# A change to a kernel

A Trainium2 kernel in Tile for eight cores. Each change is traced through the code before it is run; then its result is given, and at the end why.

## The inputs

From the reference program:

~~~python
D_MODEL = 1024
BATCH = 1
SEQ = 1024
DEPTH = 1
EPS = 1e-6
SSM_WIDTH = 512
SSM_GROUP = 16
SSM_GROUPS = SSM_WIDTH // SSM_GROUP
SSM_STATE = 64
DT_MIN = 1e-3
DT_MAX = 1e-1
NSA_HEADS = 8
NSA_KV_HEADS = 2
GQA_RATIO = NSA_HEADS // NSA_KV_HEADS
HEAD_DIM = 64
NSA_WIDTH = NSA_HEADS * HEAD_DIM
KV_WIDTH = NSA_KV_HEADS * HEAD_DIM
CMP_LEN = 32
CMP_STRIDE = 16
CMP_HIDDEN = 256
SLC_LEN = 64
N_SEL = 16
N_LOCAL = 2
WINDOW = 512
Q_BLOCK = 128
BIG = 1e4
REL_BUCKETS = 32
REL_MAX_DIST = 128
D_FF = -(-8 * D_MODEL // (3 * 256)) * 256
IN_SIZES = [SSM_WIDTH, NSA_WIDTH] + [KV_WIDTH] * 6 + [3 * NSA_HEADS, 2 * D_MODEL]
IN_COLS = sum(IN_SIZES)
IN_SPLITS = [int(v) for v in np.cumsum(IN_SIZES)[:-1]]
kernel_name = "hybrid_s5_nsa_gated_block"
~~~

The reference program's inputs, by name, type and shape, before any split over the cores:

~~~text
x: bfloat16 [1, 1024, 1024]
norm_mix_g: bfloat16 [1, 1024]
w_in: bfloat16 [1, 1024, 3864]
ssm_a_re: bfloat16 [1, 32, 64]
ssm_a_im: bfloat16 [1, 32, 64]
ssm_log_dt: bfloat16 [1, 32]
ssm_b_re: bfloat16 [1, 32, 64, 16]
ssm_b_im: bfloat16 [1, 32, 64, 16]
ssm_c_re: bfloat16 [1, 32, 16, 64]
ssm_c_im: bfloat16 [1, 32, 16, 64]
ssm_d: bfloat16 [1, 512]
ssm_w_glu: bfloat16 [1, 512, 512]
w_up_ssm: bfloat16 [1, 512, 1024]
cmp_pos_k: bfloat16 [1, 32, 64]
cmp_pos_v: bfloat16 [1, 32, 64]
cmp_w1_k: bfloat16 [1, 2048, 256]
cmp_w2_k: bfloat16 [1, 256, 64]
cmp_w1_v: bfloat16 [1, 2048, 256]
cmp_w2_v: bfloat16 [1, 256, 64]
rel_bias: bfloat16 [32, 8]
w_up_nsa: bfloat16 [1, 512, 1024]
w_out: bfloat16 [1, 1024, 1024]
norm_ffn_g: bfloat16 [1, 1024]
w_ffn_gate: bfloat16 [1, 1024, 2816]
w_ffn_up: bfloat16 [1, 1024, 2816]
w_ffn_down: bfloat16 [1, 2816, 1024]
norm_final_g: bfloat16 [1024]
~~~

## The kernel

This version passes the check below. Parts that the changes do not touch are left out, as marked.

~~~python
import math
import numpy as np
import ml_dtypes
import concourse.bass as bass
from concourse import mybir, replica_groups
from concourse.replica_groups import PhysicalAddress
BF = mybir.dt.bfloat16
F32 = mybir.dt.float32
AF = mybir.ActivationFunctionType
OP = mybir.AluOpType
AX = mybir.AxisListType
NEG = -1e30
TWO_PI = 2.0 * math.pi
MAGIC = 12582912.0
EPS = 1e-6
GROUPS = [list(range(8))]
SBUF_BYTES = 207 * 1024
S5_BYTES = 52 * 1024
def input_shard_spec():
    a = ("core_a", "core_b", "hbm")
    return {
        "x": (None, a, None),
# ... lines 23 to 37 left out
def _bucket(d):
    n = np.maximum(d, 0)
    nf = np.maximum(n, 1).astype(np.float32)
    large = 16 + (np.log(nf / np.float32(16)) / np.float32(math.log(128 / 16)) * np.float32(16)).astype(np.int32)
    large = np.minimum(large, 31)
    return np.where(n < 16, n, large)
def _onehot(d):
    oh = np.zeros((33, d.size), np.float32)
    b = _bucket(d)
    ok = d >= 0
    oh[b[ok], np.nonzero(ok)[0]] += 1.0
    oh[31, ok] -= 1.0
    oh[32, ~ok] = 1.0
    return oh
def _bf(a):
    return np.ascontiguousarray(a).astype(ml_dtypes.bfloat16)
def kernel(tc, ins, outs):
    nc = tc.nc
    V, S, P, T, D = nc.vector, nc.scalar, nc.gpsimd, nc.tensor, nc.sync
# ... lines 57 to 83 left out
    with (
        tc.sbuf_pool(name="all", bufs=1) as kp,
        tc.tile_pool(name="dram", bufs=1, space=bass.MemoryType.DRAM) as dp,
        tc.psum_pool(name="psb", bufs=2) as pb,
        tc.psum_pool(name="pss", bufs=4) as pss,
    ):
        def big(nm):
            return pb.tile([128, 1024], F32, name=nm, tag="big")
        def sm(nm, dt=F32):
            return pss.tile([128, 512 if dt == F32 else 1024], dt, name=nm, tag="sm")
        plan = {"phase": 0.0, "s5": 0.0}
        arenas = {"main": (0, SBUF_BYTES - S5_BYTES, []), "s5": (SBUF_BYTES - S5_BYTES, SBUF_BYTES, [])}
        def room(shape, dt, arena="main"):
            lo_, hi_, tiles = arenas[arena]
            n = int(np.prod(shape[1:])) * (4 if dt == F32 else 2)
            n = (n + 31) // 32 * 32
            at = lo_
            for lo, hi in sorted((o, o + s_) for o, s_, e_ in tiles if e_ >= plan["s5" if arena == "s5" else "phase"]) + [(hi_, hi_)]:
                if lo - at >= n:
                    return at, n
                at = max(at, hi)
            return None, n
        def sb(shape, dt, nm, end=9, arena="main"):
            off, n = room(shape, dt, arena)
            assert off is not None, (nm, n, plan["phase"])
            arenas[arena][2].append((off, n, end))
            return kp.tile(shape, dt, name=nm, offset=off, tag="at_" + nm, bufs=1)
        def phase(p):
            plan["phase"] = p
# ... lines 113 to 120 left out
        with tc.collective(replica_groups=GROUPS, shared_outs=[t_[:] for t_ in (kk, vv, qq, uq, hg, z, oall)], sems=7) as cc:
            sems = list(cc.sems)
            def exchange(dst, src, **pattern):
                sem = sems.pop(0)
                inc = cc.remote_dma_broadcast_einops(dst, src, remote_sem=sem, **pattern)
                cc.wait_inc(sem, inc, acquire=[dst])
            def a2a(dst, src, pattern):
                exchange(dst, src, rearrange=pattern)
# ... lines 129 to 131 left out
            def bulk(out, in_, depth=2, after=None):
                d_ = D.dma_start(out=out, in_=in_)
                if after is not None:
                    tc.add_manual_dep(d_.ins, after.ins.name, mybir.DependencyInfo(mybir.DependencyClass.Sync, mybir.DependencyReason.DATA), reason="bulk start")
                if len(chain) >= depth:
                    tc.add_manual_dep(d_.ins, chain[-depth].ins.name, mybir.DependencyInfo(mybir.DependencyClass.Sync, mybir.DependencyReason.DATA), reason="bulk chain")
                chain.append(d_)
# ... lines 139 to 154 left out
            CC = sb([64, 256], BF, "CC", 3.9)
# ... lines 156 to 212 left out
            def rstd_of(src, nm, junk):
                ss = sb([128, 1], F32, "ss_" + nm)
                S.activation(junk, src, AF.Square, accum_out=ss[:])
                ms = sb([128, 1], F32, "ms_" + nm)
                V.tensor_scalar(ms[:], ss[:], 1.0 / 1024, EPS, OP.mult, OP.add)
                r = sb([128, 1], F32, "r_" + nm)
                P.tensor_tensor(r[:], ms[:], mhalf[:], OP.pow)
                return r
# ... lines 221 to 233 left out
            d_gs = nc.inline_tensor(np.concatenate([np.tile(np.array([[1.0, 0.0]], np.float32), (4 * 128, 1)),
                                                    np.tile(np.array([[0.0, 1.0]], np.float32), (4 * 128, 1))]), name="c_gsel")
# ... lines 236 to 241 left out
            def load_gu(c):
                w_ = 384 if c < 3 else 256
                t_ = sb([128, 2, 8, w_], BF, "wgu%d" % c, 9, arena="s5")
                wgu.append(t_)
                for e, v_ in enumerate((wgr, wur)):
                    bulk(t_[:, e], v_[:, :, 384 * c:384 * c + w_])
            def load_d(c):
                n = 4 if c < 2 else 3
                t_ = sb([128, n, 1024], BF, "wd%d" % c, 9, arena="s5" if c == 0 else "main")
                wdt.append(t_)
                for e in range(0, n, 2):
                    f = min(e + 2, n)
                    bulk(t_[:, e:f], wdr[:, 4 * c + e:4 * c + f])
            def sf(shape, nm, dt=F32):
                return sb(shape, dt, nm, 4, arena="s5")
            s5v = {}
            def s5_setup():
                are, aim = lam[:, 0:4], lam[:, 4:8]
                sh3 = [128, 4, 16]
                def rnd(dst, src, E=V):
                    k_ = sf(list(dst.shape), "rk%d" % rnd.n)
                    rnd.n += 1
                    E.tensor_scalar(k_[:], src, MAGIC, None, OP.add)
                    E.tensor_scalar(k_[:], k_[:], MAGIC, None, OP.subtract)
                    E.tensor_tensor(dst, src, k_[:], OP.subtract)
# ... lines 267 to 311 left out
                R_ = sf(sh3, "R_", BF)
                I_ = sf(sh3, "I_", BF)
# ... lines 314 to 323 left out
                def cplx(nm, i0, n, a_, b_2, op, E):
                    o = sf([128, 4, n, 16], nm, BF)
                    sh = [128, 4, n, 16]
                    u1, u2 = (c_[:, 0:64 * n].rearrange("p (g n c) -> p g n c", g=4, n=n) for c_ in cpl[E])
                    E.tensor_tensor(u1, R_[:, :, i0:i0 + n].unsqueeze(3).to_broadcast(sh), a_[:].unsqueeze(2).to_broadcast(sh), OP.mult)
                    E.tensor_tensor(u2, I_[:, :, i0:i0 + n].unsqueeze(3).to_broadcast(sh), b_2[:].unsqueeze(2).to_broadcast(sh), OP.mult)
                    E.tensor_tensor(o[:], u1, u2, op)
                    return o
# ... lines 332 to 364 left out
                CB = cplx("CB", 8, 8, Cb, Ca, OP.subtract, P)
                yield
                PB = cplx("PB", 7, 8, bs, bx, OP.add, V)
                PBx = cplx("PBx", 7, 8, bx, bs, OP.subtract, P)
                CA = cplx("CA", 0, 16, Ca, Cb, OP.add, P)
# ... lines 370 to 380 left out
                PT = sf([128, 8, 128], "PT", BF)
# ... lines 382 to 393 left out
                MT = sf([128, 4, 128], "MT", BF)
# ... lines 395 to 397 left out
            def s5_run():
                uqf = uq[:].rearrange("p r t -> p (r t)")
                uqs = uqf.rearrange("p (j s) -> p s j", s=8)
                psU = sm("ps_U")
                for g in range(4):
                    for b in range(8):
                        T.matmul(psU[:, 128 * g:128 * g + 128], wselt[:, g, 112 - 16 * b:240 - 16 * b], uqs[:, 7 - b],
                                 start=(b == 0), stop=(b == 7))
                U = sf([128, 4, 128], "U", BF)
                S.copy(U[:].rearrange("p g j -> p (g j)"), psU[:])
                yield
                PT, rho, CA, CB, cosT, sinT = (s5v[n] for n in ("PT", "rho", "CA", "CB", "cosT", "sinT"))
                psX0 = sm("ps_X0")
                psX1 = sm("ps_X1")
                for g in range(4):
                    T.matmul(psX0[:, 128 * g:128 * g + 128], PT[:, g], U[:, g], start=True, stop=True)
                for g in range(4):
                    T.matmul(psX1[:, 128 * g:128 * g + 128], PT[:, 4 + g], U[:, g], start=True, stop=True)
                W1 = sf([128, 512], "W1")
                W2 = sf([128, 512], "W2")
                V.tensor_tensor(W1[:], cosT, psX0[:], OP.mult)
                V.tensor_tensor(W2[:], sinT, psX1[:], OP.mult)
                yield
                V.tensor_tensor(W1[:], W1[:], W2[:], OP.subtract)
                G = sf([128, 512], "G")
                V.tensor_tensor_scan(G[:], rho[:].rearrange("p g j -> p (g j)"), W1[:], 0.0, OP.mult, OP.add)
                Gv = G[:].rearrange("p (g j) -> p g j", g=4)
                P.tensor_tensor(Gc[:, :, 1:129], Gv, cosT.rearrange("p (g j) -> p g j", g=4), OP.mult)
                P.tensor_tensor(Gs[:, :, 1:129], Gv, sinT.rearrange("p (g j) -> p g j", g=4), OP.mult)
                yield
                psY = sm("ps_Y")
                for g in range(4):
                    o = psY[:, 128 * g:128 * g + 128]
                    T.matmul(o, U[:, g], s5v["MT"][:, g], start=True, stop=False)
                    T.matmul(o, Gc[:, g, 0:128], CA[:, g, 8:16].rearrange("p n c -> p (n c)"), start=False, stop=False)
                    T.matmul(o, Gs[:, g, 0:128], CB[:, g].rearrange("p n c -> p (n c)"), start=False, stop=True)
                y32 = W2
                S.copy(y32[:], psY[:])
                yield
                y2 = W1
                P.tensor_tensor(y2[:], y32[:], y32[:], OP.mult)
                P.tensor_scalar(y2[:], y2[:], 0.044715, 1.0, OP.mult, OP.add)
                P.tensor_tensor(y2[:], y2[:], y32[:], OP.mult)
                yield
                S.activation(y2[:], y2[:], AF.Tanh, scale=math.sqrt(2.0 / math.pi))
                V.tensor_scalar(y32[:], y32[:], 0.5, None, OP.mult)
                yield
                zsend = sb([128, 8, 64], BF, "zsend", 4, arena="s5")
                for g in range(4):
                    V.scalar_tensor_tensor(zsend[:, :, 16 * g:16 * g + 16], y2[:, 128 * g:128 * g + 128].rearrange("p (t c) -> p t c", t=8), 1.0,
                                           y32[:, 128 * g:128 * g + 128].rearrange("p (t c) -> p t c", t=8), OP.add, OP.mult)
                a2a(z[:], zsend[:], "R (S j) t f -> S (j t) R f")
                plan["s5"] = 4.5
                for c in range(4):
                    load_gu(c)
                load_d(0)
            setup = s5_setup()
            def step(n, gen=setup):
                for _ in range(n):
                    next(gen, None)
# ... lines 458 to 513 left out
            drow = dp.tile([1, 752], BF, name="drow")
# ... lines 515 to 520 left out
            def q_mm(ks):
                for k in ks:
                    for hl in range(2):
                        T.matmul(pq[:], (hhi, hlo)[hl][:, k], wq[:, k], start=(hl == 0 and k == 0), stop=(hl == 1 and k == 7))
# ... lines 525 to 574 left out
            a2a(uq[:], usend[:], "R p S f -> S p R f")
            step(1)
            wbr = []
            for t in range(4):
                t_ = sb([128, 8, 512], BF, "wbr%d" % t, 4)
                for h in range(2):
                    bulk(t_[:, 4 * h:4 * h + 4], wr[:, 4 * h:4 * h + 4, 1816 + 512 * t:1816 + 512 * t + 512], after=u_last if t == 0 else None)
                wbr.append(t_)
            psp_ = sm("ps_pos", BF)
            T.transpose(psp_[:, 0:32], post[:], ident[0:32, 0:32])
            posT = sb([128, 32], BF, "posT", 2)
            V.tensor_copy(posT[:], psp_[:, 0:32])
            phase(1)
            r05 = sb([128, 1], F32, "r05")
            V.tensor_scalar(r05[:], r1[:], 0.5, None, OP.mult)
            gT = sb([128, 4, 512], BF, "gT", 5)
            gat = sb([128, 8, 3], F32, "gat", 4)
            S.activation(gat[:, :, 2:3], vv[:, :, 128:129], AF.Tanh, scale=0.5)
            S.activation(gat[:, :, 0:2], vv[:, :, 129:131], AF.Tanh, scale=0.5)
            V.tensor_scalar(gat[:], gat[:], 0.5, 0.5, OP.mult, OP.add)
            osend = sb([128, 8, 64], BF, "osend", 4)
            sums = sb([128, 8, 3], F32, "sums", 4)
            mx = sb([128, 8, 3], F32, "mx", 4)
            obuf = sb([128, 8, 192], F32, "obuf", 4)
            eP = [sb([128, 1024], BF, "eP%d" % b, 4) for b in range(3)]
            pTs = [sb([128, 1024], BF, "pTs%d" % b, 4) for b in range(3)]
            eC = sb([128, 8, 64], BF, "eC", 4)
            pCT = sb([128, 4, 128], BF, "pCT", 4)
            st = {}
            phase(2.5)
            wglu = sb([128, 4, 512], BF, "wglu", 5)
            bulk(wglu[:], ins["ssm_w_glu"][0].rearrange("(k p) n -> p k n", p=128))
            wus = sb([128, 4, 1024], BF, "wus", 5)
            wun = sb([128, 4, 1024], BF, "wun", 5)
            wout = sb([128, 8, 1024], BF, "wout", 5)
            for t_, nm, n in ((wus, "w_up_ssm", 4), (wun, "w_up_nsa", 4), (wout, "w_out", 8)):
                v_ = ins[nm][0].rearrange("(k p) n -> p k n", p=128)
                for k in range(0, n, 2):
                    bulk(t_[:, k:k + 2], v_[:, k:k + 2])
            def scores(ps, i, t, j0):
                first, second = [], []
                for b0 in range(j0, i + 1, 4):
                    b1 = min(b0 + 4, i + 1)
                    o = ps[:, 128 * (b0 - j0):128 * (b1 - j0)]
                    first.append((o, qq[:, i], kk[:, b0:b1, t], True, False))
                    for j in range(b0, b1):
                        oj = ps[:, 128 * (j - j0):128 * (j - j0) + 128]
                        if j == i - 1 and j + 1 < b1:
                            first.append((ps[:, 128 * (j - j0):128 * (j - j0) + 256], jmat, hk[:, 0:256], False, False))
                        elif j == i - 1:
                            first.append((oj, jmat, hk[:, 0:128], False, False))
                        elif j == i and j == b0:
                            first.append((oj, jmat, hk[:, 128:256], False, False))
                        if t == 1 and i - j == 4:
                            first.append((oj, jmat, h4, False, False))
                    second.append((o, qsw[:, i], kk[:, b0:b1, t], False, True))
                for o_, a, b, st_, sp_ in first + second:
                    T.matmul(o_, a, b, start=st_, stop=sp_, skip_group_check=True)
            def stage1(u, i, t):
                j0 = 0 if t == 0 else max(0, i - 4)
                n = i + 1 - j0
                ps = big("pS")
                scores(ps, i, t, j0)
                V.tensor_reduce(mx[:, i, t:t + 1], ps[:, 0:128 * n], axis=AX.X, op=OP.max, negate=True)
                st[u] = (ps, j0, n)
            def exps(u, i, t):
                ps, j0, n = st[u]
                S.activation(eP[u % 3][:, 0:128 * n], ps[:, 0:128 * n], AF.Exp, bias=mx[:, i, t:t + 1], accum_out=sums[:, i, t:t + 1])
            def flip(u, i, t):
                ps, j0, n = st[u]
                pt = sm("pT", BF)
                for e in range(n):
                    T.transpose(pt[:, 128 * e:128 * e + 128], eP[u % 3][:, 128 * e:128 * e + 128], ident)
                (S.copy if t == 0 else V.tensor_copy)(pTs[u % 3][:, 0:128 * n], pt[:, 0:128 * n])
            def pv(u, i, t):
                ps, j0, n = st.pop(u)
                if t == 0:
                    st[i, "o"] = sm("pO")
                pO = st[i, "o"]
                for e in range(n):
                    T.matmul(pO[:, 64 * t:64 * t + 64], pTs[u % 3][:, 128 * e:128 * e + 128], vv[:, j0 + e, 64 * t:64 * t + 64], start=(e == 0), stop=(e == n - 1))
                if t == 1:
                    S.copy(obuf[:, i, 0:128], pO[:, 0:128])
            def combine(i0):
                sl = sums[:, i0:i0 + 4]
                V.tensor_scalar(sl, sl, 1e-30, None, OP.max)
                V.reciprocal(sl, sl)
                V.tensor_tensor(sl, sl, gat[:, i0:i0 + 4], OP.mult)
                ob = obuf[:, i0:i0 + 4].rearrange("p i (t c) -> p i t c", t=3)
                V.tensor_tensor(ob, ob, sl.unsqueeze(3).to_broadcast([128, 4, 3, 64]), OP.mult)
                V.tensor_tensor(ob[:, :, 0], ob[:, :, 0], ob[:, :, 1], OP.add)
                V.tensor_tensor(osend[:, i0:i0 + 4], ob[:, :, 0], ob[:, :, 2], OP.add)
            def compress():
                psh = sm("ps_hb")
                for l in range(32):
                    T.matmul(psh[:, 0:1], w1bd[:, l], posT[:, l:l + 1], start=(l == 0), stop=(l == 31))
                yield
                hb = sb([128, 1], F32, "hb", 4)
                V.tensor_copy(hb[:], psh[:, 0:1])
                psc = sm("ps_c")
                for l in range(32):
                    T.matmul(psc[:, 64 * (l // 16):64 * (l // 16) + 64], w1bd[:, l], kk[:, :, 2, l % 16:128:16], start=(l % 16 == 0), stop=(l % 16 == 15))
                yield
                hx1 = sb([128, 64], F32, "hx1", 4)
                S.activation(hx1[:], psc[:, 0:64], AF.Identity, bias=hb[:])
                V.tensor_tensor(hx[:, 0:63], psc[:, 65:128], hx1[:, 0:63], OP.add)
                hy = sb([128, 64], F32, "hy", 4)
                V.tensor_tensor(hy[:], hx[:], hx[:], OP.mult)
                V.tensor_scalar(hy[:], hy[:], 0.044715, 1.0, OP.mult, OP.add)
                V.tensor_tensor(hy[:], hy[:], hx[:], OP.mult)
                S.activation(hy[:], hy[:], AF.Tanh, scale=math.sqrt(2.0 / math.pi))
                yield
                V.tensor_scalar(hx[:], hx[:], 0.5, None, OP.mult)
                hs = sb([128, 64], BF, "hs", 4)
                V.scalar_tensor_tensor(hs[:], hy[:], 1.0, hx[:], OP.add, OP.mult)
                exchange(hg[:], hs[:], repeat="R p f -> S p R f")
                yield
                for g in range(2):
                    P.tensor_scalar(w2m[0:64, 4 * g:4 * g + 4, 0:64], w2r[0:64], gsel[0:64, g:g + 1], None, OP.mult)
                    P.tensor_scalar(w2m[0:64, 4 * g:4 * g + 4, 64:128], w2r[0:64], gsel[0:64, g:g + 1], None, OP.mult)
                    P.tensor_scalar(w2m[64:128, 4 * g:4 * g + 4, 128:192], w2r[64:128], gsel[64:128, g:g + 1], None, OP.mult)
                yield
            def cmp_branch():
                yield from compress()
                hgd = sb([128, 8, 2, 64], BF, "hgd", 4)
                V.tensor_copy(hgd[:], hg[:].unsqueeze(2).to_broadcast([128, 8, 2, 64]))
                psk2 = sm("ps_kc")
                for r in range(8):
                    T.matmul(psk2[:, 0:64], w2m[:, r, 0:128], hg[:, r], start=(r == 0), stop=(r == 7))
                for r in range(8):
                    T.matmul(psk2[:, 64:128], hgd[:, r].rearrange("p a n -> p (a n)"), w2m[:, r, 128:192], start=(r == 0), stop=(r == 7))
                kch = sb([128, 64], BF, "kch", 4)
                V.tensor_copy(kch[:, 0:63], psk2[:, 0:63])
                V.tensor_copy(kct[0:64, 0:63], kch[0:64, 0:63])
                V.tensor_tensor(kct[64:128, 0:63], psk2[64:128, 0:63], kch[64:128, 0:63], OP.subtract)
                V.tensor_copy(vct[0:64, 0], psk2[0:64, 64:128])
                V.tensor_copy(vct[64:128, 1], psk2[64:128, 64:128])
                yield
                pc = sm("pC")
                for i in range(8):
                    o = pc[:, 64 * i:64 * i + 64]
                    T.matmul(o, qq[:, i], kct[:], start=True, stop=False)
                    T.matmul(o, qsw[:, i], kct[:], start=False, stop=False)
                    T.matmul(o, fz[:], selc[:, 56 - 8 * i:120 - 8 * i], start=False, stop=True)
                V.tensor_reduce(mx[:, :, 2], pc[:].rearrange("p (i n) -> p i n", i=8), axis=AX.X, op=OP.max, negate=True)
                V.tensor_scalar(mx[:, :, 2], mx[:, :, 2], 1e20, None, OP.min)
                for i in range(8):
                    S.activation(eC[:, i], pc[:, 64 * i:64 * i + 64], AF.Exp, bias=mx[:, i, 2:3], accum_out=sums[:, i, 2:3])
                yield
                ptc = sm("pTc", BF)
                for i in range(4):
                    T.transpose(ptc[:, 128 * i:128 * i + 128], eC[:, 2 * i:2 * i + 2].rearrange("p a n -> p (a n)"), ident)
                V.tensor_copy(pCT[:].rearrange("p a n -> p (a n)"), ptc[:, 0:512])
                yield
                poc = sm("pOc")
                for i in range(8):
                    T.matmul(poc[:, 64 * i:64 * i + 64], pCT[:, i // 2], vct[:, i % 2], start=True, stop=True)
                S.copy(obuf[:, :, 128:192], poc[:].rearrange("p (i c) -> p i c", i=8))
                yield
            def tok_t(src, nm):
                p_ = sm("pt_" + nm, BF)
                o = sb([128, 4, 128], BF, nm, 9)
                for k in range(4):
                    T.transpose(p_[:, 128 * k:128 * k + 128], src[:, 128 * k:128 * k + 128], ident)
                V.tensor_copy(o[:].rearrange("p k t -> p (k t)"), p_[:, 0:512])
                return o
            ztl = {}
            def z_tail():
                zT = tok_t(z[:].rearrange("p r f -> p (r f)"), "zT")
                pgl = sm("pgl")
                for m in range(4):
                    for k in range(4):
                        T.matmul(pgl[:, 128 * m:128 * m + 128], wglu[:, k, 128 * m:128 * m + 128], zT[:, k], start=(k == 0), stop=(k == 3))
                gl = sb([128, 512], BF, "gl", 9)
                S.activation(gl[:], pgl[:], AF.Tanh, scale=0.5)
                yield
                z2 = sb([128, 4, 128], BF, "z2", 9)
                V.scalar_tensor_tensor(z2[:].rearrange("p k t -> p (k t)"), gl[:], 1.0, zT[:].rearrange("p k t -> p (k t)"), OP.add, OP.mult)
                yield
                ta = sb([128, 2, 512], F32, "ta", 9)
                tb_ = sb([128, 2, 512], F32, "tb_", 9)
                tt = sb([128, 2, 512], BF, "tt", 9)
                for n in range(2):
                    pa = sm("pa")
                    for k in range(4):
                        T.matmul(pa[:], z2[:, k], wus[:, k, 512 * n:512 * n + 512], start=(k == 0), stop=(k == 3))
                    V.scalar_tensor_tensor(ta[:, n], gT[:, n], 1.0, pa[:], OP.add, OP.mult)
                    yield
                ztl.update(ta=ta, tb_=tb_, tt=tt)
            def gates():
                for qd in range(4):
                    pg = sm("pg")
                    for h in range(2):
                        for k in range(4 * h, 4 * h + 4):
                            T.matmul(pg[:], hhi[:, k], wbr[qd][:, k], start=(k == 0), stop=(k == 7))
                        if h == 1:
                            S.activation(gT[:, qd], pg[:], AF.Tanh, scale=r05[:])
                        yield
            units = [(i, t) for i in range(7, -1, -1) for t in range(2)]
            gens = {"s": setup, "r": s5_run(), "c": cmp_branch(), "g": gates(), "z": z_tail()}
            plan_it = ['s r', 's c', 'r c', 'r c', 's r', 'c r', 'r', 'r', 'r c', '', 'c g', 'c g', 'c g z', 'c z g', 'z g', 'z g', 'z g', 'z g']
            nu = len(units)
            for u in range(nu + 2):
                if u < nu:
                    stage1(u, *units[u])
                if 0 <= u - 1 < nu:
                    flip(u - 1, *units[u - 1])
                if u < nu:
                    exps(u, *units[u])
                if u >= 2:
                    pv(u - 2, *units[u - 2])
                for g in plan_it[u].replace(" ", ""):
                    next(gens[g], None)
                if u == 14:
                    combine(4)
            combine(0)
            a2a(oall[:], osend[:], "R p S f -> S p R f")
            for g in 'zzz':
                next(gens[g], None)
            phase(4.5)
            load_d(1)
            load_d(2)
            gffn = sb([128, 8], BF, "gffn")
            D.dma_start(out=gffn[:], in_=ins["norm_ffn_g"][0].rearrange("(p k) -> p k", k=8))
            gfin = sb([128, 1024], BF, "gfin", 9)
            D.dma_start(out=gfin[:], in_=bass.AP(ins["norm_final_g"], 0, [[0, 128], [1, 1024]]))
            hTx = sb([128, 8, 128], BF, "hTx")
            part = sb([128, 1024], BF, "part")
            fin = [sb([128, 1024], BF, "fin%d" % r) for r in range(7)]
            for t_ in fin:
                P.memset(t_[:], 0.0)
            order.__exit__(None, None, None)
        phase(5)
        with tc.collective(replica_groups=GROUPS, shared_outs=[hTx[:], part[:]] + [t_[:] for t_ in fin], sems=9) as c2:
            oT = tok_t(oall[:].rearrange("p r f -> p (r f)"), "oT")
            ta, tb_, tt = (ztl[n] for n in ("ta", "tb_", "tt"))
            tT = sb([128, 8, 128], BF, "tT", 9)
            for n in range(2):
                pn = sm("pn")
                for k in range(4):
                    T.matmul(pn[:], oT[:, k], wun[:, k, 512 * n:512 * n + 512], start=(k == 0), stop=(k == 3))
                V.scalar_tensor_tensor(tb_[:, n], gT[:, 2 + n], 1.0, pn[:], OP.add, OP.mult)
                V.scalar_tensor_tensor(tt[:, n], ta[:, n], 0.5, tb_[:, n], OP.mult, OP.add)
                ptt = sm("ptt", BF)
                for k in range(4):
                    T.transpose(ptt[:, 128 * k:128 * k + 128], tt[:, n, 128 * k:128 * k + 128], ident)
                S.copy(tT[:, 4 * n:4 * n + 4].rearrange("p k t -> p (k t)"), ptt[:, 0:512])
            pw = big("pw")
            x1 = sb([128, 1024], F32, "x1", 9)
            for n in range(2):
                for k in range(8):
                    T.matmul(pw[:, 512 * n:512 * n + 512], tT[:, k], wout[:, k, 512 * n:512 * n + 512], start=(k == 0), stop=(k == 7))
                V.scalar_tensor_tensor(x1[:, 512 * n:512 * n + 512], pw[:, 512 * n:512 * n + 512], 0.5, x[:, 512 * n:512 * n + 512], OP.mult, OP.add)
            r2 = rstd_of(x1[:], "ffn", xn[:])
            h2 = sb([128, 1024], BF, "h2", 9)
            V.tensor_scalar(h2[:], x1[:], r2[:], None, OP.mult)
            h2v = h2[:].rearrange("t (p k) -> t k p", k=8)
            hT2 = sb([128, 8, 128], BF, "hT2", 9)
            ps2 = sm("ps_h2", BF)
            ps2v = ps2[:].rearrange("p (k t) -> p k t", k=8)
            for k in range(8):
                T.transpose(ps2v[:, k], h2v[:, k], ident)
            for hh in range(2):
                V.tensor_tensor(hT2[:, 4 * hh:4 * hh + 4], ps2v[:, 4 * hh:4 * hh + 4],
                                gffn[:, 4 * hh:4 * hh + 4].unsqueeze(2).to_broadcast([128, 4, 128]), OP.mult)
            def to_peer(dst, src, sem):
                for arm in tc.SwitchCoreId([mybir.EngineType.Pool], n=128):
                    to = replica_groups.get_hbm_peer(arm.pa)
                    c2.remote_dma(dst, src, remote_sem=c2.sems[sem], pid=to.peer_pid, routing_id=to.peer_routing_id, dma_engine_mask=to.peer_dma_mask)
                c2.wait_inc(c2.sems[sem], 16, acquire=[dst])
            to_peer(hTx[:], hT2[:], 0)
            act = [sb([128, 11, 128], BF, "act%d" % b, 9) for b in range(2)]
            def gate_up(src, dst):
                for m0 in range(0, 11, 2):
                    nb = min(2, 11 - m0)
                    pf = sm("pf")
                    for e in range(2):
                        for b in range(nb):
                            m = m0 + b
                            for k in range(8):
                                T.matmul(pf[:, 256 * e + 128 * b:256 * e + 128 * b + 128], wgu[m // 3][:, e, k, 128 * (m % 3):128 * (m % 3) + 128], src[:, k],
                                         start=(k == 0), stop=(k == 7))
                    w_ = 128 * nb
                    tg = tgs[(m0 // 2) % 2]
                    t2 = t2s[(m0 // 2) % 2]
                    S.activation(tg[:, 0:w_], pf[:, 0:w_], AF.Tanh, scale=0.5)
                    V.scalar_tensor_tensor(t2[:, 0:w_], tg[:, 0:w_], 1.0, pf[:, 0:w_], OP.add, OP.mult)
                    V.tensor_tensor(dst[:, m0:m0 + nb].rearrange("p m t -> p (m t)"), t2[:, 0:w_], pf[:, 256:256 + w_], OP.mult)
            def down(a_):
                pd = [sm("pd%d" % n) for n in range(2)]
                for n in range(2):
                    for m in range(11):
                        T.matmul(pd[n][:], a_[:, m], wdt[m // 4][:, m % 4, 512 * n:512 * n + 512], start=(m == 0), stop=(m == 10))
                return pd
            tgs = [sb([128, 256], F32, "tg%d" % b) for b in range(2)]
            t2s = [sb([128, 256], F32, "t2_%d" % b) for b in range(2)]
            gate_up(hT2, act[0])
            gate_up(hTx, act[1])
            pdx = down(act[1])
            psend = sb([128, 1024], BF, "psend")
            S.activation(psend[:, 0:512], pdx[0][:], AF.Copy, scale=0.5)
            V.tensor_scalar(psend[:, 512:1024], pdx[1][:], 0.5, None, OP.mult)
            to_peer(part[:], psend[:], 1)
            pd = down(act[0])
            x2 = sb([128, 1024], F32, "x2", 9)
            ss3 = sb([128, 2], F32, "ss3")
            xg = sb([128, 1024], F32, "xg", 9)
            for n in range(2):
                h_ = slice(512 * n, 512 * n + 512)
                V.tensor_tensor(x1[:, h_], x1[:, h_], part[:, h_], OP.add)
            for n in range(2):
                h_ = slice(512 * n, 512 * n + 512)
                V.scalar_tensor_tensor(x2[:, h_], pd[n][:], 0.5, x1[:, h_], OP.mult, OP.add)
                S.activation(xn[:, h_], x2[:, h_], AF.Square, accum_out=ss3[:, n:n + 1])
            ms3 = sb([128, 1], F32, "ms3")
            V.tensor_scalar(ms3[:], ss3[:, 0:1], ss3[:, 1:2], None, OP.add)
            V.tensor_scalar(ms3[:], ms3[:], 1.0 / 1024, EPS, OP.mult, OP.add)
            r3 = sb([128, 1], F32, "r3")
            P.tensor_tensor(r3[:], ms3[:], mhalf[:], OP.pow)
            V.tensor_tensor(xg[:], x2[:], gfin[:], OP.mult)
            yo = sb([128, 1024], BF, "yo", 9)
            V.tensor_scalar(yo[:, 0:640], xg[:, 0:640], r3[:], None, OP.mult)
            S.activation(yo[:, 640:1024], xg[:, 640:1024], AF.Copy, scale=r3[:])
            for arm in tc.SwitchCoreId([mybir.EngineType.Pool], n=256):
                rank = arm.logical % 8
                if rank == 0:
                    for r in range(1, 8):
                        src = replica_groups.logical_to_physical_core_id(arm.logical + r, arm.node_id_4)
                        mask_ = replica_groups.get_dma_mask_from_physical(src, arm.pa.phys)
                        c2.wait_inc(c2.sems[1 + r], bin(mask_).count("1"), acquire=[fin[r - 1][:]])
                else:
                    to = PhysicalAddress.from_phys(replica_groups.logical_to_physical_core_id(arm.logical - rank, arm.node_id_4))
                    c2.remote_dma(fin[rank - 1][:], yo[:], remote_sem=c2.sems[1 + rank], pid=to.pnc, routing_id=to.rid,
                                  dma_engine_mask=replica_groups.get_dma_mask_from_physical(arm.pa.phys, to.phys))
        D.dma_start(out=outs[0][0, 0:128], in_=yo[:])
        for r in range(1, 8):
            D.dma_start(out=outs[0][0, 128 * r:128 * r + 128], in_=fin[r - 1][:])
~~~

## The check

Each version is built for the chip and then run in the instruction-level simulator with its race detector on. The run must end, and the outputs must be finite and agree with the reference within bounds. A version can fail by a data race, a semaphore race, a deadlock, NaN or inf, wrong values, a read of memory that it has not written, or a refusal by the build. The simulator fills memory that was never written with NaN and refuses most reads of bytes that still belong to an earlier tile. Tile gives a tile its slot at its first write; tiles of one tag take their slots in the order in which the code first writes them, while other ready work may be reordered; a deadlock over slots is found when the kernel is built.

## Change 1, to the kernel above

~~~diff
--- before.py
+++ after.py
@@ -772,7 +772,7 @@
                         yield
             units = [(i, t) for i in range(7, -1, -1) for t in range(2)]
             gens = {"s": setup, "r": s5_run(), "c": cmp_branch(), "g": gates(), "z": z_tail()}
-            plan_it = ['s r', 's c', 'r c', 'r c', 's r', 'c r', 'r', 'r', 'r c', '', 'c g', 'c g', 'c g z', 'c z g', 'z g', 'z g', 'z g', 'z g']
+            plan_it = ['s c', 's r c', '', 's r', 'r c', 'r c', '', 'g r', 'g r', 'g', 'g r', 'g r c', 'c', 'c z', 'c z', 'z', 'z', 'z g']
             nu = len(units)
             for u in range(nu + 2):
                 if u < nu:
@@ -789,7 +789,7 @@
                     combine(4)
             combine(0)
             a2a(oall[:], osend[:], "R p S f -> S p R f")
-            for g in 'zzz':
+            for g in 'ggg':
                 next(gens[g], None)
             phase(4.5)
             load_d(1)
~~~

### Trace

1. The diff, in order.
 - Hunk 1 replaces the `plan_it` list. It alters at which `u` the generators s, r, c, g, z advance, and so the code order of their tiles in tag "sm", their `sb` allocations and the two exchanges inside r and c.
 - Hunk 2 turns the tail after the last a2a from 'zzz' into 'ggg', three nexts on `gates`.

2. List shape. `nu` is 16 and u runs 0..17, so 18 entries are needed. The new list has 18. No index error.

3. Advances per generator, new list.
 - s: u=0,1,3, three. The old list also gave three (0,1,4).
 - r: u=1,3,4,5,7,8,10,11, eight.
 - c: u=0,1,4,5,11,12,13,14, eight. The old list gave nine (1,2,3,5,8,10,11,12,13).
 - g: u=7,8,9,10,11,17, six, plus three in the tail.
 - z: u=13..17, five.

4. Does r finish? `s5_run` yields after U, after W1/W2, after Gc/Gs, after y32, after the y2 products and after Tanh: six yields, seven segments. The seventh (zsend, a2a, load_gu, load_d(0)) comes at u=10; the eighth next does nothing. The second r segment reads `s5v["PT"]` and others at u=3, after the third s of the same entry; the old order ran it after two. MT is read at u=5, after all three s steps. Most of `s5_setup` is left out, but s comes no later relative to r than before. Closed.

5. Do g and z finish? `gates` has 4 x 2 = 8 segments and receives nine nexts. `z_tail` yields after gl, after z2, and after each n: four yields, with `ztl.update` in the fifth segment, at u=17. So `ztl` is filled before `ta, tb_, tt = (ztl[n] ...)`. z's third segment (u=15) reads gT[:,0] and its fourth gT[:,1]; the second and fourth g nexts wrote them at u=8 and u=10. gT[:,2] is written at u=17, gT[:,3] in the tail, before c2. z itself arrives by the a2a at u=10; z starts at u=13. Closed.

6. Semaphore order: `sems.pop(0)` in c's fourth segment (hg, u=5) precedes the pop in r's seventh (z, u=10). Formerly u=5 and u=7. Same assignment.

7. Slots of tag "sm", four. The fifth g opens pg for qd=2 at u=11 and its second half comes at u=17, so one slot is held across six units. pO holds another between t=0 and t=1. Two remain for pT and the c or z tiles, whose readers are written right behind their writers and do not depend on pg. Slots come from a free pool, so nothing has to wait on pg's slot in particular. No cycle is visible.

8. Does c finish? Segments of `cmp_branch`, with their u:
 - (1) psh, u=0; (2) psc, u=1; (3) Tanh on hy, u=4; (4) exchange of hs, u=5; (5) w2m, u=11;
 - (6) hgd, psk2, kct, vct, u=12; (7) pc and eC with sums[:, :, 2], u=13; (8) ptc and pCT, u=14;
 - (9) poc and `S.copy(obuf[:, :, 128:192], ...)`: needs a ninth next.
 The tail is 'ggg' and gives c none. Segment 9 is never emitted.

9. Who else writes obuf columns 128:192? `obuf` is made by `sb([128, 8, 192], F32, "obuf", 4)`. `pv` writes only `obuf[:, i, 0:128]`. `combine` multiplies `ob` in place, reading it first. No other printed line writes columns 128:192, and the left-out lines in that stretch precede the tile's creation.

10. Who reads them? At u=14, `combine(4)` runs `V.tensor_tensor(ob, ob, sl...)` on obuf[:, 4:8] with all three groups t=0..2, that is columns 0:192. The group at t=2 was never written in this tile. `combine(0)` does the same for rows 0..3. `sums[:, :, 2]` is valid, so only the compressed branch's output is missing. The bytes hold NaN, or data of an earlier tile at that arena offset; either is a read of memory not written.

11. Weighing. The missing ninth c step is certain on every schedule: the read in `combine(4)` meets unwritten bytes of obuf. NaN in osend and the output would only follow from that read. The long-held pg slot is a lesser risk and closes through the free pool. The forecast is a failure by a read of never-written memory.

Verdict before the run: it reads memory that it has not written, or goes out of bounds (chance of passing: 3 in 100).

### Result

The version read memory that it had not written, or went out of bounds.

~~~text
concourse.bass_interp.WorkerFailure: Worker process crashed during simulation: 1 (exit code 1), 2 (exit code 1), 3 (exit code 1), 4 (exit code 1), 5 (exit code 1), 6 (exit code 1), 8 (exit code 1)
Worker 1 raised RuntimeError: Attempt to read data for sbuf tensor obuf_515 (id: 122) accessed memory that's potentially conflicting with
- wkv_135 (line 110, id: 21)
(The other workers' errors are in this exception's `raised`, and on stderr.)
~~~

## Trying a fix

Step 8 found it, and steps 9 and 10 give the reader: obuf_515 (id 122) is obuf, whose columns 128:192 still hold bytes of wkv_135 (id 21, line 110). The plan must supply a ninth c no later than u=14, before combine(4); entry u=9 has room.

~~~diff
--- before.py
+++ after.py
@@ -773,5 +773,5 @@
             units = [(i, t) for i in range(7, -1, -1) for t in range(2)]
             gens = {"s": setup, "r": s5_run(), "c": cmp_branch(), "g": gates(), "z": z_tail()}
-            plan_it = ['s c', 's r c', '', 's r', 'r c', 'r c', '', 'g r', 'g r', 'g', 'g r', 'g r c', 'c', 'c z', 'c z', 'z', 'z', 'z g']
+            plan_it = ['s c', 's r c', '', 's r', 'r c', 'r c', '', 'g r', 'g r', 'g c', 'g r', 'g r c', 'c', 'c z', 'c z', 'z', 'z', 'z g']
             nu = len(units)
             for u in range(nu + 2):
~~~

The w2m segment moves to u=9, and the later segments of c to u=11 through 14, so obuf columns 128:192 are written before combine(4) reads them. Both exchanges and the order of sb allocations stay. The new risk is poc at u=14 beside the open pg and pO: two of four slots remain, and pg's second half waits on nothing later. A fault hidden behind the stopped run is possible but unlikely. Chance of passing: 90 in 100.

The patched version passed the check.

The run confirms that a ninth c cures the fault: the copy into `obuf` is now written before `combine(4)`. It was not run on a chip. It adds no ordering of its own and keeps the change's regrouping; it gives up only where the change put c's fifth to eighth segments, each now one or two units earlier. A second c in the u=14 entry would also mend it. The message names no instruction, but `combine` holds the only reads of `obuf` in the code, and every left-out line precedes the tile's creation.

## Why change 1 failed

The code decides this: every column that `combine` reads must have its write traced first, and only c's ninth advance traces the write of columns 128:192. Tile orders only accesses that the Python has written. Before the change the ninth c came at u=13, one unit ahead of `combine(4)`.

A chip would be harmed (not run): it would mix whatever those bytes last held into `osend` in place of the compressed branch.

The trace in hindsight. The forecast was right, by the true cause. Steps 8 to 10 decided it, and they hold. So do the counts in steps 3 to 5.

Step 10 left two outcomes open, NaN or an earlier tile's bytes; the message settles it as the latter. Step 7's remark that slots "come from a free pool" names the allocator's rule, but that no cycle arises from the long-held `pg` slot was partly a guess. The patched version has the same g entries and passed, so in that order the hold does not deadlock. Step 4 rested partly on left-out lines of `s5_setup`, and the patched version keeps the same s and r entries.

To carry over. When a schedule string that advances Python generators is rewritten, count each generator's segments (one more than its yields where code follows the last yield) against its advances, tail included, and check that the segment writing a buffer is emitted before the first reader of that buffer.
